# A change to a kernel

A Trainium2 kernel in raw Bass. Each change is traced through the code before it is run; then its result is given, and at the end why.

## The inputs

From the reference program:

~~~python
D_MODEL = 1024
BATCH = 1
SEQ = 256
DEPTH = 2
DEC_BATCH = 8
DEC_SEQ = 4
PAST_LEN = 256
PAGE_SIZE = 128
N_HEADS = 8
HEAD_DIM = D_MODEL // N_HEADS
IDX_HEADS = 8
IDX_DIM = 64
IDX_TOPK = 256
IDX_QBLOCK = 64
ATTN_SCALE = HEAD_DIM ** -0.5
ATTN_SPLITS = (N_HEADS * HEAD_DIM,
               2 * N_HEADS * HEAD_DIM,
               3 * N_HEADS * HEAD_DIM,
               3 * N_HEADS * HEAD_DIM + IDX_HEADS * IDX_DIM,
               3 * N_HEADS * HEAD_DIM + IDX_HEADS * IDX_DIM + IDX_DIM)
ATTN_IN = 3 * N_HEADS * HEAD_DIM + IDX_HEADS * IDX_DIM + IDX_DIM + IDX_HEADS
GM_CHUNK = 128
GM_WIDTH = D_MODEL
GM_GROUPS = 8
GM_GROUP_DIM = GM_WIDTH // GM_GROUPS
D_FF = 2816
N_EXPERTS = 8
TOP_K_EXPERTS = 2
D_FF_EXPERT = 3584
N_ATTN_LAYERS = (DEPTH + 1) // 2
N_GMLP_LAYERS = DEPTH // 2
EPS = 1e-6
NEG = -1e30
kernel_name = 'dsa_gmlp_hybrid_step'
~~~

The reference program's inputs, by name, type and shape:

~~~text
x_prompt: float32 [1, 256, 1024]
x_sample: float32 [8, 4, 1024]
cache_k: float32 [1, 20, 128, 8, 128]
cache_v: float32 [1, 20, 128, 8, 128]
cache_kidx: float32 [1, 20, 128, 64]
page_table: int32 [8, 2]
norm_mix: float32 [2, 1024]
norm_ffn: float32 [2, 1024]
attn_w_in: float32 [1, 1024, 3656]
attn_g_q: float32 [1, 128]
attn_g_k: float32 [1, 128]
attn_g_kidx: float32 [1, 64]
attn_w_out: float32 [1, 1024, 1024]
gm_w_in: float32 [1, 1024, 2048]
gm_ln_g: float32 [1, 1024]
gm_ln_b: float32 [1, 1024]
gm_w_s: float32 [1, 8, 128, 128]
gm_b_s: float32 [1, 8, 128]
gm_w_out: float32 [1, 1024, 1024]
ffn_w_gate: float32 [1, 1024, 2816]
ffn_w_up: float32 [1, 1024, 2816]
ffn_w_down: float32 [1, 2816, 1024]
moe_w_router: float32 [1, 1024, 8]
moe_w_gate: float32 [1, 8, 1024, 3584]
moe_w_up: float32 [1, 8, 1024, 3584]
moe_w_down: float32 [1, 8, 3584, 1024]
~~~

## The kernel

This version passes the check below. Parts that the changes do not touch are left out, as marked.

~~~python
import itertools
from contextlib import ExitStack
import concourse.bass as bass
from concourse import mybir
from concourse.alu_op_type import AluOpType as ALU
F32 = mybir.dt.float32
F32R = mybir.dt.float32r
I32 = mybir.dt.int32
ACT = mybir.ActivationFunctionType
AX = mybir.AxisListType
P = 128
D = 1024
KD = D // P
NP = 256
NSEQ, TS = 8, 4
NS = NSEQ * TS
T = NP + NS
ROWS = [P, P, NS]
H, HD = 8, 128
IH, ID = 8, 64
PAST = 256
PAGES = PAST // P
WS = PAST + TS
TOPK_P, TOPK_S = 64, 65
DFF, DFE = 2816, 3584
NFB = DFF // P
E = 8
CH = 512
NCH = DFE // CH
# ... lines 30 to 36 left out
MAXBLK = (T + P - 1) // P
ITEMS = E * MAXBLK
FAR = 1000.0
V_AT = 11
QU = 4
WRING = 4
NV = 5
WD = 3
GATE, UP, DOWN = range(3)
HALF = SLOT // 2
BODY = []
for _c in range(1, NCH + 1):
    BODY += [(GATE, _c), (UP, _c), (DOWN, _c - 1)]
LAST = BODY[:-3] + BODY[-1:]
PRO = [(GATE, 0), (UP, 0)]
PER_ITEM = len(BODY)
HI = 2 * PER_ITEM
HPRO = 2 * len(PRO)
# ... lines 55 to 58 left out
        self.banks, self.full_sem, self.freed_sem = banks, full, freed
        self.order, self.index = [], {}
    def add(self, name, consumer):
        self.index[name] = len(self.order)
        self.order.append(consumer)
    def ap(self, name):
        return self.banks[self.index[name] % len(self.banks)]
    def full(self, name):
        return self.full_sem, self.index[name] + 1
    def freed(self, name):
        n = self.index[name]
        who = self.order[n]
        return self.freed_sem[who], self.order[:n + 1].count(who)
    def free_sem(self, name):
        return self.freed_sem[self.order[self.index[name]]]
    def room(self, engine, name):
        n = self.index[name] - len(self.banks)
        if n >= 0:
            who = self.order[n]
            engine.wait_ge(self.freed_sem[who], self.order[:n + 1].count(who))
def build(nc, a, out):
    ctx = ExitStack()
    def sem(name):
        return ctx.enter_context(nc.semaphore(name))
    def sb(name, shape, dt=F32, stack=None):
        return (stack or ctx).enter_context(nc.sbuf_tensor(name, shape, dt))
    def both(name, shape, stack=None):
        with ExitStack() as under:
            bits12 = sb(name + "_r", shape, F32R, stack=under)
        return sb(name, shape, stack=stack), bits12
# ... lines 89 to 91 left out
    qix = sb("qix", [P, NSEQ, IH, TS], stack=idx)
    kisq = sb("kisq", [P, T], stack=idx)
    rls = sb("rls", [P, 2, WS], stack=idx)
# ... lines 95 to 105 left out
    iota = sb("iota", [P, P])
# ... lines 107 to 113 left out
    gT = sb("gT", [P, 35], stack=trunk)
    rt = sb("rt", [P, T], stack=trunk)
    rk = sb("rk", [P, 4], stack=trunk)
    early = ExitStack()
    hE, hE_r = both("hE", [P, KD, T], early)
# ... lines 119 to 132 left out
    kiT = sb("kiT", [P, T], stack=early)
# ... lines 134 to 173 left out
    kipT = sb("kipT", [P, NSEQ * PAGES, P], stack=early)
# ... lines 175 to 201 left out
    moe = ExitStack()
# ... lines 203 to 206 left out
    slot_of = sb("slot_of", [P, 3, ITEMS + 1], stack=moe)
    comb = sb("comb", [P, 3, ITEMS + 1], stack=moe)
    cnt_i = sb("cnt_i", [1, 1], I32, stack=moe)
    pick = sb("pick", [P, 3, P], F32R, stack=moe)
    pickT = sb("pickT", [P, 3 * P], F32R, stack=moe)
# ... lines 212 to 220 left out
    ysb, ysbh = both("ysbh", [P, D], moe)
    xgr, ysbl = both("ysbl", [P, D], moe)
    heTh = sb("heTh", [P, CH], F32R, stack=moe)
# ... lines 224 to 228 left out
    ex = sb("ex", [P, 3, E], stack=route)
    cden = sb("cden", [P, 3, 4], stack=route)
    pos = sb("pos", [P, 3, E], stack=route)
    cnt = sb("cnt", [P, 8], stack=route)
    route.close()
    heTl = sb("heTl", [P, CH], F32R, stack=moe)
    he = sb("he", [P, CH], stack=moe)
    xtok = sb("xtok", [P, 3, D], stack=moe)
# ... lines 237 to 239 left out
    wr = sb("wr", [P, KD, E], stack=router_only)
    wrg = sb("wrg", [P, KD, NS], stack=router_only)
# ... lines 242 to 248 stand in the diff
    mine = sb("mine", [P, 3, 2, 2, E], stack=moe)
    first = sb("first", [P, 3, E], stack=moe)
    row_at = sb("row_at", [P, 3, 2], I32, stack=moe)
    slots_from = sb("slots_from", [P, 2], I32, stack=moe)
    slots_to = sb("slots_to", [P, 2], I32, stack=moe)
    ss = sb("ss", [P, 2, 4], stack=moe)
    rtok = sb("rtok", [P, 4], stack=moe)
    moe.close()
    slot_rows = nc.dram_tensor("slot_rows", [ITEMS * P, 2], I32).ap()
    x_rows = nc.dram_tensor("x_rows", [T + P, D], F32).ap()
    z_rows = nc.dram_tensor("z_rows", [T + P, D], F32).ap()
    banks = [ctx.enter_context(nc.psum_tensor(f"bank{i}", [P, 512], F32)) for i in range(8)]
    a_full, a_act, a_dve = sem("a_full"), sem("a_act"), sem("a_dve")
    b_full, b_act, b_dve = sem("b_full"), sem("b_act"), sem("b_dve")
    A = Bank(banks[0:6], a_full, {"act": a_act, "dve": a_dve})
    B = Bank(banks[6:8], b_full, {"act": b_act, "dve": b_dve})
# ... lines 265 to 270 left out
    par_ok, kisq_ok, kiroot, kiT_ok, kip2_ok, kieps_ok = (sem(n) for n in ("par_ok", "kisq_ok", "kiroot", "kiT_ok", "kip2_ok", "kieps_ok"))
    hg_ready = sem("hg_ready")
    score_ok, masked, smask_ok, selw_ok = (sem(n) for n in ("score_ok", "masked", "smask_ok", "selw_ok"))
    qsq, qroot, qk_ok = (sem(n) for n in ("qsq", "qroot", "qk_ok"))
    neg_ok, exp_ok, p_ok = (sem(n) for n in ("neg_ok", "exp_ok", "p_ok"))
    kt_free, part_used = sem("kt_free"), sem("part_used")
    v_head, v_tail, v_used, o_used = (sem(n) for n in ("v_head", "v_tail", "v_used", "o_used"))
    pair_ok, stat_zero, stat_head = (sem(n) for n in ("pair_ok", "stat_zero", "stat_head"))
    qz_ok = sem("qz_ok")
    stored, kv_stored = sem("stored"), sem("kv_stored")
    ln_ok, lnroot, ws_ok, wsS_ok = (sem(n) for n in ("ln_ok", "lnroot", "ws_ok", "wsS_ok"))
    mk_ok, mix_ok, ln_bad = (sem(n) for n in ("mk_ok", "mix_ok", "ln_bad"))
    moe_zero, neg_m1, ex_ok, sel_ok, items_ok = (sem(n) for n in ("moe_zero", "neg_m1", "ex_ok", "sel_ok", "items_ok"))
    d_head, d_tail, p_tail, d_used = (sem(n) for n in ("d_head", "d_tail", "p_tail", "d_used"))
    h_head, h_tail, hh_head, hh_tail = (sem(n) for n in ("h_head", "h_tail", "hh_head", "hh_tail"))
    q_head, q_tail, q_used = sem("q_head"), sem("q_tail"), sem("q_used")
# ... lines 287 to 292 stand in the diff
        ("ss_zero", "ss_ok", "ssum_ok", "rroot", "uT_ok", "wrg_ok"))
    t_full, pg_full, ga_full, sc_full = (sem(n) for n in ("t_full", "pg_full", "ga_full", "sc_full"))
# ... lines 295 to 300 stand in the diff
        ("sg_ok", "he_ok", "heT_ok", "xg_ok", "pickT_ok", "y_ok", "pick_ok", "sc_ok"))
    SCORES = {3 + g: g for g in range(6)}
# ... lines 303 to 307 left out
        A.add(("xt", c), "dve")
    B.add(("ssq", 0), "act")
# ... lines 310 to 316 stand in the diff
    A.add("wrep", "dve")
    for n in range(16):
# ... lines 319 to 331 stand in the diff
            A.add(("vs", 1), "dve")
    B.add(("qkn", 15), "act")
    for half in range(2):
# ... lines 335 to 337 left out
        for half in range(2):
# ... lines 339 to 374 left out
    for half in range(2):
# ... lines 376 to 394 left out
    for half in range(2):
# ... lines 396 to 404 left out
    w_gi, w_go = a["gm_w_in"][0], a["gm_w_out"][0]
    Q0, K0, V0, QI0 = 0, H * HD, 2 * H * HD, 3 * H * HD
# ... lines 407 to 413 stand in the diff
    stream += [(("kp", i), A.full(("ktr", 4 * i + 3, 1))) for i in range(4)]
    stream += [(("vp", i), A.full(("ov", i, 1))) for i in range(4)]
    stream += [(("wo", i), A.full(("wo", 4 * i + 3))) for i in range(2)]
    for i in range(6):
        last = min(4 * i + 3, NFB - 1)
        stream += [(("fg", i), A.full(("fg", last))), (("fu", i), A.full(("fu", last)))]
    for half in range(2):
        for part in range(3):
# ... lines 422 to 436 left out
    for half in range(2):
# ... lines 438 to 441 left out
    for half in range(2):
        for part in range(3):
            quarters += [(("fd", half, part), "rows", q) for q in range(min(8, NFB - 8 * part) // 2)]
    for half in range(2):
# ... lines 446 to 468 left out
    def of_pair(g, pg, e, part, bank=None):
# ... lines 470 to 476 left out
    def arrival(i, g):
        s = expert_slot(g)
        return w_in[s], i * (16 * PER_ITEM // RING) + 16 * (base_count[s] + g // RING + 1)
    def hi_buf(n):
        return wqh[:, n % NH, :] if n else first_hi[:]
    def lo_buf(n):
        return wql[:, n % NH, :]
# ... lines 484 to 487 left out
    def half_of(g, h, ring=ring):
        return ring[expert_slot(g)][:, HALF * h:HALF * h + HALF]
# ... lines 490 to 506 left out
    o_y = out["y_prompt"][0], out["y_sample"].rearrange("b t d -> (b t) d")
# ... lines 508 to 515 left out
    def rows_of(pair, m):
        return pair[0][P * m:P * m + P, :] if m < 2 else pair[1]
    heTh2, heTl2 = (t[:, 0:4, :].rearrange("p k s -> p (k s)") for t in (xgh, xgl))
    block = ctx.enter_context(nc.Block())
    @block.sync
    def _(sp):
# ... lines 522 to 590 left out
        for g, (kind, c) in enumerate(PRO + BODY):
            if g < RING:
                sp.wait_ge(*stream[N0 + g - RING][1])
            else:
                sp.wait_ge(q_tail, U0 + 2 * (g - RING + 1))
            expert_tile(c // NCH, g, kind, c % NCH)
        sp.wait_ge(items_ok, 1)
        last_item = sp.value_load(cnt_i[0:1, 0:1], min_val=E - 1, max_val=ITEMS - 1)
        def expert_body(i, tiles):
            for t, (kind, c) in enumerate(tiles):
                g = len(PRO) + t
                sp.wait_ge(q_tail, i * HI + (U0 + 2 * (g - RING + 1)))
                expert_tile((i + c // NCH) % E, g, kind, c % NCH)
# ... lines 604 to 609 stand in the diff
        def link(ins):
            done[0] += 1
            ins.then_inc(pchain, 1)
            pool.wait_ge(pchain, done[0])
# ... lines 614 to 617 left out
        def select(t, op, fill, base, pattern, cm):
            return nc.gpsimd.affine_select(out=t, in_=t, compare_op=op, fill=fill, base=base, pattern=pattern,
                                           channel_multiplier=cm)
# ... lines 621 to 663 left out
        for part in range(2):
# ... lines 665 to 678 left out
        pool.wait_ge(*A.freed(("go", KD - 1)))
# ... lines 680 to 683 left out
        last = nc.gpsimd.memset(htok[2 * NS:P, 4, :].bitcast(F32), 0.0)
# ... lines 685 to 687 left out
        link(nc.gpsimd.tensor_scalar(ex[:], sel[:], 1.0, -NEG, ALU.subtract, ALU.mult))
        link(nc.gpsimd.tensor_tensor(ex[:], ex[:], lg[:, :, 0:E], ALU.add))
        pool.wait_ge(rroot, 2)
        link(nc.gpsimd.tensor_tensor(cden[:, 0:2, 0], r8[:, 0:2, 0], rtok[:, 0:2], ALU.mult))
        link(nc.gpsimd.tensor_tensor(cden[0:NS, 2, 0:1], r8[0:NS, 2, 0:1], rtok[0:NS, 2:3], ALU.mult))
# ... lines 693 to 715 stand in the diff
        for m in range(3):
            pool.dma_start(x_rows[P * m + P:P * m + P + ROWS[m], :], token_rows(m, 0).bitcast(F32)).then_inc(x_set, 16)
# ... lines 718 to 724 left out
        for m in range(3):
            pool.dma_start(z_rows[P * m + P:P * m + P + ROWS[m], :], xtok[0:ROWS[m], m, :]).then_inc(z_set, 16)
        pool.dma_start(z_rows[0:P, :], xtok[:, 0, :]).then_inc(z_in, 16)
# ... lines 728 to 749 left out
        parts = mine[:].rearrange("p m c k e -> p (m c k) e")
        for n in (4, 2, 1):
# ... lines 752 to 758 stand in the diff
                pool.indirect_dma_start(
                    out=slot_rows, in_=entry[0:ROWS[m], m, choice, :], in_offset=None,
                    out_offset=bass.IndirectOffsetOnAxis(ap=row_at[0:ROWS[m], m, choice:choice + 1], axis=0))\
# ... lines 762 to 771 left out
        def look_up(dst, item, landed):
            pool.sem_inc(looks, 1)
            pool.dma_start(dst[:], slots_of_item[bass.ds(item, 1), :, :].rearrange("o p c -> (o p) c"))\
                .then_inc(landed, 16)
        with pool.Fori(0, last_item) as i:
# ... lines 777 to 779 left out
            pool.wait_ge(ga_full, i * 2 + 2)
            pool.sem_inc(gathers, 1)
            pool.indirect_dma_start(out=xgr[:], out_offset=None, in_=x_rows,
                                    in_offset=bass.IndirectOffsetOnAxis(ap=slots_from[:, 0:1], axis=0)).then_inc(xg_in, 16)
# ... lines 784 to 788 left out
            pool.sem_inc(scatters, 1)
            pool.indirect_dma_start(out=z_rows, out_offset=bass.IndirectOffsetOnAxis(ap=slots_to[:, 0:1], axis=0),
# ... lines 791 to 798 stand in the diff
        done = [0]
        def link(ins):
            done[0] += 1
            ins.then_inc(achain, 1)
            act.wait_ge(achain, done[0])
        def copy(dst, src):
            return nc.scalar.activation(dst, src, ACT.Copy)
        def store(dst, src):
            nonlocal N_STORED
            N_STORED += 1
            act.dma_start(dst, src).then_inc(stored, 16)
        split = [0]
        def heads_before(stop):
            while split[0] < stop:
                n = split[0]
                act.wait_ge(*arrived_at[quarters[n][0]])
                ahead, first = (WRING, 0) if n < F0 else (WD, F0)
                if n >= first + ahead:
                    act.wait_ge(d_used, n - ahead + 1)
                copy(its_heads(n), in_tile(n)).then_inc(d_head, 1)
                split[0] += 1
# ... lines 820 to 843 left out
        nc.scalar.activation(hT[:, 4:8, :], xT[:, 4:8, :], ACT.Square).then_inc(sq_act, 1)
        act.wait_ge(zeros, 1)
        def take_qi(p):
            act.wait_ge(*A.full(("qi", p)))
# ... lines 848 to 852 left out
            last.then_inc(a_act, 1)
        take_qi(0)
        act.wait_ge(*B.full(("ssq", 0)))
        nc.scalar.activation(rt[:], B.ap(("ssq", 0))[:, 0:T], ACT.Sqrt, bias=epst[:, 0:1], scale=1.0 / D)\
          .then_inc(b_act, 1)
# ... lines 858 to 882 stand in the diff
                act.wait_ge(*A.full(("is", g)))
                nc.scalar.activation(rl[:, g, :], A.ap(("is", g))[:], ACT.Relu, scale=ID ** -0.5).then_inc(a_act, 1)
            elif n == V_AT:
                act.wait_ge(*A.full(("vs", 0)))
                copy(tok[:, 2, 0:CH], A.ap(("vs", 0))[:]).then_inc(a_act, 1)
        for n in range(17):
            if n < 16:
# ... lines 890 to 892 left out
                nc.scalar.activation(sq2[:, n % 2, :], A.ap(("qk", n))[:, 0:T], ACT.Square).then_inc(qsq, 1)
                heads_before(n + 1 + WRING)
            if n >= 1:
# ... lines 896 to 899 left out
                nc.scalar.activation(rt2[:, j % 2, :], B.ap(("qkn", j))[:, 0:T], ACT.Sqrt, bias=epst[:, 0:1],
                                     scale=1.0 / HD).then_inc(b_act, 1)
# ... lines 902 to 914 left out
        def exps(u, rows, nh, w):
            act.wait_ge(neg_ok, u + 1)
            for j in range(nh):
                last = nc.scalar.activation(sm[0:rows, u % 2, w * j:w * j + w], sm[0:rows, u % 2, w * j:w * j + w],
                                            ACT.Exp, bias=st[0:rows, 2 * (u % 2), j:j + 1], scale=SCALE,
                                            accum_out=st[0:rows, 2 * (u % 2) + 1, j:j + 1])
# ... lines 921 to 1017 left out
        nc.scalar.activation(rk[0:NS, 2:3], sums[0:NS, T + 2 * E:T + 2 * E + 1], ACT.Sqrt, bias=epst[0:NS, 0:1],
                             scale=1.0 / D)
        nc.scalar.activation(rt[:], sums[:, 0:T], ACT.Sqrt, bias=epst[:, 0:1], scale=1.0 / D).then_inc(b_act, 1)
        for half in range(2):
            heads_before(GV0 + QU * half + QU + WD)
            for m in range(3):
# ... lines 1024 to 1026 left out
                nc.scalar.activation(gv[0:r, m, CH * half:CH * half + CH], A.ap(("gv", m, half))[0:r, :], ACT.Gelu,
                                     scale=rk[0:r, m:m + 1]).then_inc(a_act, 1)
# ... lines 1029 to 1047 left out
        def half_squares(m, half):
            r = ROWS[m]
            out = xtok[0:r, m, CH:D] if half == 0 else squares[0:r, m, :]
            nc.scalar.activation(out, A.ap(("xo", m, half))[0:r, :], ACT.Square,
                                 accum_out=ss[0:r, half, m:m + 1]).then_inc(ss_ok, 1)
# ... lines 1053 to 1077 left out
        for half in range(2):
            if half:
                take_xtok(2, 1)
            for m in range(3):
                act.wait_ge(*A.full(("ho", m, half)))
                r = ROWS[m]
                nc.scalar.activation(token_rows(m, 0)[:, CH * half:CH * half + CH], A.ap(("ho", m, half))[0:r, :], ACT.Copy,
                                     scale=rtok[0:r, m:m + 1]).then_inc(hoh_ok, 1)
        GA_BANK = [banks[7], banks[1]]
        def take_gathered(bank, half):
            return copy(xgh[:, 4 * half:4 * half + 4, :], bank[:].rearrange("p (k s) -> p k s", k=4)).then_inc(xgh_ok, 1)
        def silu(i, c):
            nc.scalar.activation(he[:], banks[c % NCH % 2][:], ACT.Silu).then_inc(sg_ok, 1)
        def take_heT(i, c, dst):
            act.wait_ge(t_full, i * NCH + (c + 1))
# ... lines 1093 to 1108 stand in the diff
        act.wait_ge(items_ok, 1)
        last_item = act.value_load(cnt_i[0:1, 0:1], min_val=E - 1, max_val=ITEMS - 1)
        def act_body(i, tiles):
# ... lines 1112 to 1129 stand in the diff
                    act.wait_ge(ga_full, i * 2 + (half + 3))
                    take_gathered(GA_BANK[half], half)
            if not last:
                act.wait_ge(*after_half(i, halves - 1))
                act.wait_ge(to_in, i * 16 + 16)
            act.wait_ge(z_in, i * 16 + 16)
            for half in range(2):
# ... lines 1137 to 1139 left out
                elif last:
                    act.wait_ge(*after_half(i, halves - 1))
                if last:
                    copy(ysbh[:, part], banks[4 + half][:]).then_inc(yh_ok, 1)
                else:
                    nc.scalar.activation(ysb[:, part], banks[4 + half][:], ACT.Copy,
                                         scale=slots_to[:, 1:2].bitcast(F32))\
                        .then_inc(y_out, 1)
# ... lines 1148 to 1157 stand in the diff
        v = nc.vector
        done = [0]
        def link(ins):
            done[0] += 1
            ins.then_inc(chain, 1)
            dve.wait_ge(chain, done[0])
# ... lines 1164 to 1206 left out
        def take_qi(p):
# ... lines 1208 to 1213 left out
            last.then_inc(a_dve, 1)
# ... lines 1215 to 1220 left out
        for c in range(KD):
            v.tensor_tensor(hN[:, c, :], hE[:, c, :], rt[:], ALU.mult).then_inc(h_ready, 1)
        take_qi(3)
        dve.wait_ge(h_ready, KD)
        v.tensor_copy(hs[:], hN[:, :, NP:T]).then_inc(hs_ok, 1)
# ... lines 1226 to 1239 stand in the diff
        v.tensor_tensor(selw[:, 1, :], selm[:, 1, :], A.ap("wrep")[:, 0:NS], ALU.mult).then_inc(a_dve, 1)
        def take_sample_scores():
            dve.wait_ge(*A.full("isel"))
            v.tensor_copy(scs[:], A.ap("isel")[0:NS, 0:WS]).then_inc(a_dve, 1)
# ... lines 1244 to 1267 left out
        def rounds():
# ... lines 1269 to 1290 left out
            v.tensor_scalar(madd_s[:, PAST:PAST + NS], madd_s[:, PAST:PAST + NS], NEG, None, ALU.add).then_inc(mk_ok, 1)
            yield
        choosing = itertools.chain(scores(), rounds())
        for n in range(16):
            dve.wait_ge(*B.freed(("qkn", n)))
            link(v.reciprocal(rt2[:, n % 2, :], rt2[:, n % 2, :]))
# ... lines 1297 to 1303 stand in the diff
                v.tensor_copy(tok[:, 2, CH:D], A.ap(("vs", 1))[:]).then_inc(a_dve, 1)
            for _ in range(0 if n < 4 else 1 if n < 9 else 2):
# ... lines 1306 to 1308 left out
        for name, dst in (("v", tok), ("kt", ktok)):
            for m in range(3):
                r = ROWS[m]
                dve.wait_ge(*A.full((name, m, 1)))
                v.tensor_copy(dst[0:r, m, CH:D], A.ap((name, m, 1))[0:r, :]).then_inc(a_dve, 1)
        def softmax_in(u, rows, nh, w, bank, mask, freed=a_dve):
# ... lines 1315 to 1364 left out
        halves = []
# ... lines 1366 to 1418 left out
        for half in range(2):
# ... lines 1420 to 1492 left out
        def minus(dst, src, head):
            return v.tensor_tensor(dst, src, head.bitcast(F32), ALU.subtract)
        def tail(i, n):
            dve.wait_ge(q_head, i * HI + (n + 1))
            minus(lo_buf(n), half_of(n // 2, n % 2), hi_buf(n)).then_inc(q_tail, 1)
# ... lines 1498 to 1506 left out
        v.tensor_copy(lg[:, 0:2, 0:E], B.ap("rt")[:, 0:2 * E].rearrange("p (m e) -> p m e", m=2))
        v.tensor_copy(lg[0:NS, 2, 0:E], B.ap("rt")[0:NS, 2 * E:3 * E]).then_inc(b_dve, 1)
# ... lines 1509 to 1545 left out
        v.scalar_tensor_tensor(out=pos[:, 0:2, :], in0=B.ap("pos")[:, 0:2 * E].rearrange("p (m e) -> p m e", m=2),
                               scalar=FAR, in1=sel[:, 0:2, :], op0=ALU.add, op1=ALU.mult)
        v.scalar_tensor_tensor(out=pos[0:NS, 2, :], in0=B.ap("pos")[0:NS, 2 * E:3 * E], scalar=FAR, in1=sel[0:NS, 2, :],
                               op0=ALU.add, op1=ALU.mult).then_inc(b_dve, 1)
        v.tensor_copy(cnt[:, 0:E], B.ap("pos")[:, 3 * E:4 * E]).then_inc(cnt_ok, 1)
# ... lines 1551 to 1568 left out
        dve.wait_ge(many, 2)
        v.tensor_tensor(r8[0:1, 2, 7:8], r8[0:1, 2, 5:6], r8[0:1, 2, 6:7], ALU.add).then_inc(many, 1)
        rows_tail(2, 1)
# ... lines 1572 to 1581 stand in the diff
            part = slice(4 * half, 4 * half + 4)
            minus(xgl[:, part, :], bank[:].rearrange("p (k s) -> p k s", k=4), xgh[:, part, :]).then_inc(xg_ok, 1)
        def hidden(i, c):
            dve.wait_ge(sg_ok, i * NCH + (c + 1))
            v.tensor_tensor(he[:], he[:], banks[2 + c % NCH % 2][:], ALU.mult).then_inc(he_ok, 1)
        def heT_tails(i, c, low, high):
            dve.wait_ge(heTh_ok, i * NCH + (c + 1))
            minus(low, banks[6][:], high).then_inc(heT_ok, 1)
        gathered_tails(banks[6], 0, 1)
# ... lines 1591 to 1597 stand in the diff
        combine()
        dve.wait_ge(items_ok, 1)
        last_item = dve.value_load(cnt_i[0:1, 0:1], min_val=E - 1, max_val=ITEMS - 1)
        def dve_body(i, tiles):
            halves = 2 * len(tiles)
            last = tiles is LAST
            for p in range(3, halves if last else halves + 3):
                ends = last and p == halves - 2
# ... lines 1606 to 1616 stand in the diff
                if p == LAST_PICK and last:
                    dve.wait_ge(ga_full, 2)
# ... lines 1619 to 1621 left out
            for half in range(2 if last else 0):
                part = slice(CH * half, CH * half + CH)
                dve.wait_ge(yh_ok, half + 1)
                minus(ysbl[:, part], banks[4 + half][:], ysbh[:, part]).then_inc(y_ok, 1)
        GA_BANK = [banks[7], banks[1]]
        dve.wait_ge(late_ok, 1)
# ... lines 1628 to 1636 stand in the diff
        mm = nc.tensor.matmul
        tr = nc.tensor.transpose
        def weights(name):
# ... lines 1640 to 1651 left out
        def project(group, tile, col, ready, rhs=hT, k=KD, width=P, ncols=T):
            A.room(pe, group)
            for c in range(k):
                if ready is not None:
                    pe.wait_ge(ready[0], ready[1] + c)
                last = mm(A.ap(group)[0:width, 0:ncols], tile[:, c, col:col + width], rhs[:, c, 0:ncols],
                          start=(c == 0), stop=(c == k - 1))
            last.then_inc(a_full, 1)
# ... lines 1660 to 1686 left out
        def project_tokens_split(name, half, n0, tails, seen=None):
# ... lines 1688 to 1721 left out
        for p in range(4):
            project(("qi", p), w3("qi"), P * p, (hg_ready, 1) if p == 0 else None, hE)
            if p == 1:
                B.room(pe, ("ssq", 0))
                pe.wait_ge(sq_dve, 1)
                mm(B.ap(("ssq", 0))[:, 0:T], ones[:], hT[:, 0, :], start=True, stop=True).then_inc(b_full, 1)
        weights("kiwi")
        kw = w3("kiwi", SMALLW)
        A.room(pe, "wi")
        for m in range(2):
            for c in range(KD):
                mm(A.ap("wi")[:, IH * m:IH * m + IH], hE[:, c, P * m:P * m + P], kw[:, c, 2 * ID:SMALLW],
                   start=(c == 0), stop=(c == KD - 1))
        for c in range(KD):
# ... lines 1736 to 1742 stand in the diff
            for j in range(4):
                last = tr(A.ap(("kipt", q))[:, P * j:P * j + P],
                          kip[:, 4 * q + j, :, :].rearrange("p a d -> p (a d)"), ident[:])
            last.then_inc(a_full, 1)
        A.room(pe, "wrep")
        pe.wait_ge(*A.freed("wi"))
        pe.wait_ge(const, 2)
        mm(A.ap("wrep")[:, 0:NS], rep8[:], wiT[:], start=True, stop=True).then_inc(a_full, 1)
        B.room(pe, "kissq")
        pe.wait_ge(kieps_ok, 1)
        mm(B.ap("kissq")[:, 0:T], ident[:], kieps[:], start=True, stop=False)
# ... lines 1754 to 1780 stand in the diff
                    pe.wait_ge(*A.freed(("iss", g)))
                    last = mm(A.ap("isel")[0:NS, 0:WS], selw[:, g, :], rls[:, g, :], start=(g == 0), stop=(g == 1))
                last.then_inc(a_full, 1)
            if n in SCORES:
                g = SCORES[n]
# ... lines 1786 to 1793 left out
                last.then_inc(a_full, 1)
            if n == V_AT:
                pe.wait_ge(hs_ok, 1)
                for half in range(2):
                    A.room(pe, ("vs", half))
                    weights(("v", half))
                    for c in range(KD):
                        rows = slice(NS * (c % 4), NS * (c % 4) + NS)
# ... lines 1802 to 1814 left out
        for half in range(2):
# ... lines 1816 to 1830 left out
        def keys_dot(n):
# ... lines 1832 to 1836 left out
            for h in range(H):
                g, rows, q0 = h // 4, slice(NS * (h % 4), NS * (h % 4) + NS), NS * (NSEQ * h + b) - TS * b
# ... lines 1839 to 1848 left out
        for h in range(H):
            rows = slice(NS * (h % 4), NS * (h % 4) + NS)
# ... lines 1851 to 1953 left out
        for half in range(2):
# ... lines 1955 to 1974 left out
        for half in range(2):
# ... lines 1976 to 1999 left out
        def router(chunks):
            for c in chunks:
                pe.wait_ge(*A.freed(("go", c)))
            for c in chunks:
                rows = slice(NS * (c % 4), NS * (c % 4) + NS)
# ... lines 2005 to 2045 left out
        for m in range(4):
            r = ROWS[m] if m < 3 else P
            parts = list(range(min(m, 2) + 1)) if m < 3 else [0, 1, 2]
            for k in parts:
                kr = ROWS[k]
                left = upper[0:kr, 0:r] if k == m else ones[0:kr, 0:r]
# ... lines 2052 to 2055 left out
        def gather_columns(half, bank):
            for m, low in ((0, 0), (0, 1), (1, 0), (1, 1), (2, 0)):
# ... lines 2058 to 2061 left out
                rows = token_rows(m, low) if m < 2 else htok[:, 4, :]
# ... lines 2063 to 2066 left out
            last.then_inc(ga_full, 1)
        def turn_rows(half, bank):
            for j in range(4):
                c = 4 * half + j
# ... lines 2071 to 2080 stand in the diff
            w_h, w_l = hi_buf(n), lo_buf(n)
            if kind != DOWN:
                bank = banks[2 * kind + c % NCH % 2][:]
                for j in range(4):
                    k, part = 4 * h + j, slice(CH * j, CH * j + CH)
# ... lines 2086 to 2088 left out
            else:
# ... lines 2090 to 2093 left out
                for j, k in steps:
                    left = slice(P * (2 * h + j), P * (2 * h + j) + P)
# ... lines 2096 to 2114 left out
        for half in range(2):
# ... lines 2116 to 2122 left out
        def pe_body(i, tiles):
            last = tiles is LAST
            for p in range(2 * len(tiles)):
# ... lines 2126 to 2150 left out
                if p in TURN_ROWS and not last:
# ... lines 2152 to 2154 left out
                    else:
                        pe.wait_ge(sg_ok, i * NCH + 6)
                    turn_rows(half, (banks[7], banks[1])[half])
        with pe.Fori(0, last_item) as i:
# ... lines 2159 to 2169 stand in the diff
       "moe_w_up", "moe_w_down"]
OUTS = {
    "y_prompt": (1, NP, D), "y_sample": (NSEQ, TS, D),
    "k_prompt": (1, NP // P, P, H, HD), "v_prompt": (1, NP // P, P, H, HD), "kidx_prompt": (1, NP // P, P, ID),
    "k_sample": (1, NSEQ, TS, H, HD), "v_sample": (1, NSEQ, TS, H, HD), "kidx_sample": (1, NSEQ, TS, ID),
# ... lines 2175 to 2193 left out
~~~

## The check

Each version is built for the chip and then run in the instruction-level simulator with its race detector on. The run must end, and the outputs must be finite and agree with the reference within bounds. A version can fail by a data race, a semaphore race, a deadlock, NaN or inf, wrong values, a read of memory that it has not written, or a refusal by the build. The simulator fills memory that was never written with NaN and refuses most reads of bytes that still belong to an earlier tile.

## Change 1, to the kernel above

~~~diff
--- before.py
+++ after.py
@@ -242,7 +242,7 @@
     lgT = sb("lgT", [P, T], stack=router_only)
     router_only.close()
     wql = sb("wql", [P, NH, HALF], F32R, stack=moe)
-    empty = sb("empty", [P, ITEMS, 2], I32, stack=moe)
+    empty = sb("empty", [ITEMS, P, 2], I32, stack=moe)
     entry = sb("entry", [P, 3, 2, 2], I32, stack=moe)
     flat = sb("flat", [P, 3, E], stack=moe)
     ahead = sb("ahead", [P, 3, E], stack=moe)
@@ -287,6 +287,7 @@
     usq_ok, usum_ok, r_ok, rk_ok, silu_ok, prod_ok, gelu_ok = (sem(n) for n in
         ("usq_ok", "usum_ok", "r_ok", "rk_ok", "silu_ok", "prod_ok", "gelu_ok"))
     late_ok, cnt_ok, dup_ok, many = sem("late_ok"), sem("cnt_ok"), sem("dup_ok"), sem("many")
+    second_hi = sem("second_hi")
     y_half = sem("y_half")
     hs_ok = sem("hs_ok")
     ss_zero, ss_ok, ssum_ok, rroot, uT_ok, wrg_ok = (sem(n) for n in
@@ -295,6 +296,7 @@
     comb_ok, table_set, table_in, from_in, to_in, y_out = (sem(n) for n in
         ("comb_ok", "table_set", "table_in", "from_in", "to_in", "y_out"))
     x_set, z_set, xg_in, z_in, xtok_in = (sem(n) for n in ("x_set", "z_set", "xg_in", "z_in", "xtok_in"))
+    end_stored = sem("end_stored")
     gathers, scatters, looks = sem("gathers"), sem("scatters"), sem("looks")
     heTh_ok, xgh_ok, hoh_ok, yh_ok = (sem(n) for n in ("heTh_ok", "xgh_ok", "hoh_ok", "yh_ok"))
     sg_ok, he_ok, heT_ok, xg_ok, pickT_ok, y_ok, pick_ok, sc_ok = (sem(n) for n in
@@ -310,7 +312,7 @@
     for p in range(4):
         A.add(("qi", p), "act" if p % 2 == 0 else "dve")
     A.add("wi", "dve")
-    A.add("ki", "dve")
+    B.add("ki", "dve")
     B.add("kissq", "act")
     for q in range(4):
         A.add(("kipt", q), "act")
@@ -319,13 +321,14 @@
         A.add(("qk", n), "dve")
         if n:
             B.add(("qkn", n - 1), "act")
-        if n == 0:
+        if n == 1:
             A.add("kio", "act")
-            for g in range(2):
-                A.add(("iss", g), "act")
+            A.add(("iss", 0), "act")
         elif n == 2:
+            A.add(("iss", 1), "act")
+        elif n == 3:
             A.add("isel", "dve")
-        elif n in SCORES:
+        if n in SCORES:
             A.add(("is", SCORES[n]), "act")
         elif n == V_AT:
             A.add(("vs", 0), "act")
@@ -407,7 +410,7 @@
     KI0 = QI0 + IH * ID
     WI0 = KI0 + ID
     SMALLW = 2 * ID + IH
-    stream = [("qi", A.full(("qi", 3))), ("kiwi", A.full("ki"))]
+    stream = [("qi", A.full(("qi", 3))), ("kiwi", B.full("ki"))]
     stream += [(("q", i), A.full(("qk", 4 * i + 3))) for i in range(2)]
     stream += [(("k", i), A.full(("qk", 8 + 4 * i + 3))) for i in range(2)]
     stream += [(("v", i), A.full(("v", 2, i))) for i in range(2)]
@@ -604,6 +607,9 @@
         with sp.Fori(1, last_item) as i:
             expert_body(i, BODY)
         expert_body(last_item, LAST)
+        sp.wait_ge(sc_ok, 5)
+        sp.dma_start(o_y[1][:, 0:CH], xtok[0:NS, 2, 0:CH]).then_inc(end_stored, 16)
+        sp.wait_ge(end_stored, 16)
     @block.gpsimd
     def _(pool):
         done = [0]
@@ -693,23 +699,25 @@
         link(nc.gpsimd.tensor_scalar(cden[0:NS, 2, 0:1], cden[0:NS, 2, 0:1], -1.0, None, ALU.mult))
         nc.gpsimd.tensor_scalar(cden[:, 0:2, 0], cden[:, 0:2, 0], -1.0, None, ALU.mult).then_inc(neg_m1, 1)
         pool.wait_ge(neg_m1, 1)
+        pool.wait_ge(*arrival(0, 1))
+        pool.wait_ge(*A.freed(("go", KD - 1)))
+        nc.gpsimd.tensor_copy(hi_buf(2), half_of(1, 0)).then_inc(second_hi, 1)
+        pool.wait_ge(second_hi, 1)
+        pool.sem_inc(q_head, 1)
         nc.gpsimd.memset(comb[:], 0.0).then_inc(moe_zero, 1)
         nc.gpsimd.memset(empty[:].bitcast(F32), 0.0)
         link(nc.gpsimd.memset(pickT[:].bitcast(F32), 0.0))
         nc.gpsimd.iota(first[:], [[0, 3], [P, E]], base=0, channel_multiplier=0, allow_small_or_imprecise_dtypes=True)
-        nc.gpsimd.iota(empty[:, :, 0], [[0, ITEMS]], base=0, channel_multiplier=1)
+        nc.gpsimd.iota(empty[:, :, 0], [[1, P]], base=0, channel_multiplier=0)
         for choice in range(2):
             last = nc.gpsimd.iota(entry[:, :, choice, 0], [[P, 3]], base=P, channel_multiplier=1)
         link(last)
-        for q in range(4):
-            part = slice(q * ITEMS // 4, (q + 1) * ITEMS // 4)
-            pool.dma_start(slot_rows.rearrange("(i p) c -> p i c", p=P)[:, part, :], empty[:, part, :])\
-                .then_inc(table_set, 16)
+        pool.dma_start(slot_rows.rearrange("(i p) c -> i p c", p=P), empty[:]).then_inc(table_set, 16)
         pool.wait_ge(items_ok, 1)
-        for m in range(3):
-            r = ROWS[m]
-            for blk in range(1, MAXBLK):
-                last = nc.gpsimd.tensor_scalar(slot_of[0:r, m, E * blk:E * blk + E], pos[0:r, m, :], -FAR - P * blk, None, ALU.add)
+        for blk in range(1, MAXBLK):
+            nc.gpsimd.tensor_scalar(slot_of[:, 0:2, E * blk:E * blk + E], pos[:, 0:2, :], -FAR - P * blk, None, ALU.add)
+        for blk in range(1, MAXBLK):
+            last = nc.gpsimd.tensor_scalar(slot_of[0:NS, 2, E * blk:E * blk + E], pos[0:NS, 2, :], -FAR - P * blk, None, ALU.add)
         link(last)
         nc.gpsimd.tensor_copy(slot_of[NS:2 * NS, 2, E:ITEMS], slot_of[0:NS, 2, E:ITEMS]).then_inc(late_ok, 1)
         pool.wait_ge(hoh_ok, 6)
@@ -752,7 +760,7 @@
             two(parts[:, :, 0:n], parts[:, :, 0:n], parts[:, :, n:2 * n], ALU.add)
         nc.gpsimd.tensor_copy(row_at[:], mine[:, :, :, 0, 0])
         link(nc.gpsimd.tensor_copy(entry[:, :, :, 1].bitcast(F32), mine[:, :, :, 1, 0]))
-        pool.wait_ge(table_set, 16 * 4)
+        pool.wait_ge(table_set, 16)
         for m in range(3):
             for choice in range(2):
                 pool.sem_inc(looks, 1)
@@ -791,8 +799,11 @@
                                     in_=ysb[:], in_offset=None, compute_op=ALU.add).then_inc(z_in, 16)
         pool.wait_ge(z_in, last_item * 16 + 16)
         pool.sem_inc(scatters, 1)
-        for m in range(3):
-            pool.dma_start(xtok[0:ROWS[m], m, :], z_rows[P * m + P:P * m + P + ROWS[m], :]).then_inc(xtok_in, 16)
+        for m in range(2):
+            pool.dma_start(xtok[:, m, :], z_rows[P * m + P:P * m + 2 * P, :]).then_inc(xtok_in, 16)
+        for half in range(2):
+            pool.dma_start(xtok[NS * half:NS * half + NS, 2, 0:CH], z_rows[3 * P:3 * P + NS, CH * half:CH * half + CH])\
+                .then_inc(xtok_in, 16)
     @block.scalar
     def _(act):
         nonlocal N_STORED
@@ -858,25 +869,25 @@
         take_qi(2)
         act.wait_ge(sq_dve, 1)
         h_heads(h_ready, 0, hN)
-        heads_before(2)
-        act.wait_ge(*A.full("ki"))
-        nc.scalar.activation(kisq[:], A.ap("ki")[:, 0:T], ACT.Square).then_inc(kisq_ok, 1)
-        heads_before(3)
+        heads_before(WRING)
+        act.wait_ge(*B.full("ki"))
+        nc.scalar.activation(kisq[:], B.ap("ki")[:, 0:T], ACT.Square).then_inc(kisq_ok, 1)
         for q in range(4):
             act.wait_ge(*A.full(("kipt", q)))
             copy(kipT[:, 4 * q:4 * q + 4, :], A.ap(("kipt", q))[:].rearrange("p (a s) -> p a s", a=4)).then_inc(a_act, 1)
         act.wait_ge(*B.full("kissq"))
         nc.scalar.activation(rt[:], B.ap("kissq")[:, 0:T], ACT.Sqrt, scale=1.0 / P).then_inc(b_act, 1)
         def take_indexer(n):
-            if n == 0:
+            if n == 1:
                 act.wait_ge(*A.full("kio"))
                 kio = A.ap("kio")[:, 0:3 * P].rearrange("p (m d) -> p m d", m=3)
                 copy(kitok[:, 0:2, :], kio[:, 0:2, 0:ID])
                 copy(kitok[0:NS, 2, :], kio[0:NS, 2, 0:ID]).then_inc(a_act, 1)
-                for g in range(2):
-                    act.wait_ge(*A.full(("iss", g)))
-                    nc.scalar.activation(rls[:, g, :], A.ap(("iss", g))[:, 0:WS], ACT.Relu, scale=ID ** -0.5)\
-                      .then_inc(a_act, 1)
+            if n in (1, 2):
+                g = n - 1
+                act.wait_ge(*A.full(("iss", g)))
+                nc.scalar.activation(rls[:, g, :], A.ap(("iss", g))[:, 0:WS], ACT.Relu, scale=ID ** -0.5)\
+                  .then_inc(a_act, 1)
             elif n in SCORES:
                 g = SCORES[n]
                 act.wait_ge(h_tail, KD)
@@ -1093,16 +1104,17 @@
             copy(dst, banks[6][:]).then_inc(heTh_ok, 1)
         act.wait_ge(*B.full("rt"))
         head(0, 1)
-        for half in range(2):
-            act.wait_ge(ga_full, half + 1)
-            take_gathered(banks[6 + half], half)
-        for n in range(2, HPRO + 3):
+        act.wait_ge(ga_full, 1)
+        take_gathered(banks[6], 0)
+        act.wait_ge(neg_m1, 1)
+        for m in range(3):
+            nc.scalar.activation(ex[0:ROWS[m], m, :], ex[0:ROWS[m], m, :], ACT.Exp, bias=cden[0:ROWS[m], m, 0:1],
+                                 scale=rtok[0:ROWS[m], m:m + 1], accum_out=cden[0:ROWS[m], m, 1:2]).then_inc(ex_ok, 1)
+        act.wait_ge(ga_full, 2)
+        take_gathered(banks[7], 1)
+        act.wait_ge(*arrival(0, 1))
+        for n in range(3, HPRO + 3):
             head(0, n)
-            if n == HPRO:
-                act.wait_ge(neg_m1, 1)
-                for m in range(3):
-                    nc.scalar.activation(ex[0:ROWS[m], m, :], ex[0:ROWS[m], m, :], ACT.Exp, bias=cden[0:ROWS[m], m, 0:1],
-                                         scale=rtok[0:ROWS[m], m:m + 1], accum_out=cden[0:ROWS[m], m, 1:2]).then_inc(ex_ok, 1)
             if n == HPRO:
                 act.wait_ge(q_used, U0 + 2)
                 silu(0, 0)
@@ -1112,18 +1124,20 @@
             halves = 2 * len(tiles)
             last = tiles is LAST
             for p in range(3, halves if last else halves + 3):
+                if last and p == halves - 1:
+                    take_heT(i, NCH - 1, heTh2)
                 head(i, HPRO + p)
                 kind, c = BODY[p // 2 % PER_ITEM]
-                if p < halves and tiles[p // 2][0] == DOWN and (p % 2 == 0 or tiles[p // 2] == LAST[-1] and last):
+                if p < halves and p % 2 == 0 and tiles[p // 2][0] == DOWN:
                     c = tiles[p // 2][1]
-                    if c < NCH - 1 or not last or p % 2:
-                        take_heT(i, c, heTh2 if c == NCH - 1 and last else heTh[:])
                     if c < NCH - 1 or not last:
+                        take_heT(i, c, heTh[:])
                         act.wait_ge(*after_half(i, place(GATE, c + 1)))
                         silu(i, c + 1)
                 if p == TURN_PICK + 2 and last:
                     act.wait_ge(pg_full, 1)
-                    copy(pickT[:, 0:T], banks[7][:, 0:T]).then_inc(pickT_ok, 1)
+                    copy(pickT[:, 0:NP], banks[7][:, 0:NP])
+                    copy(pickT[:, NP + NS:NP + 2 * NS], banks[7][:, NP:T]).then_inc(pickT_ok, 1)
                 if p in TAKE and not last:
                     half = TAKE[p]
                     act.wait_ge(*after_half(i, place(UP, NCH - 1, half)))
@@ -1148,10 +1162,12 @@
         with act.Fori(0, last_item) as i:
             act_body(i, BODY)
         act_body(last_item, LAST)
-        for k in range(6):
-            m, part = k % 3, slice(CH * (k // 3), CH * (k // 3) + CH)
+        for k in range(4):
+            m, part = k % 2, slice(CH * (k // 2), CH * (k // 2) + CH)
             act.wait_ge(sc_ok, k + 1)
-            store(rows_of(o_y, m)[:, part], xtok[0:ROWS[m], m, part])
+            store(rows_of(o_y, m)[:, part], xtok[:, m, part])
+        act.wait_ge(sc_ok, 5)
+        store(o_y[1][:, CH:D], xtok[NS:2 * NS, 2, 0:CH])
         act.wait_ge(stored, 16 * N_STORED)
     @block.vector
     def _(dve):
@@ -1226,14 +1242,14 @@
         dve.wait_ge(*A.full("wi"))
         v.tensor_scalar(wi[:], A.ap("wi")[:, 0:2 * IH].rearrange("p (m h) -> p m h", m=2), IH ** -0.5, None, ALU.mult)
         v.tensor_scalar(wiT[:], A.ap("wi")[0:IH, 64:64 + NS], IH ** -0.5, None, ALU.mult).then_inc(a_dve, 1)
-        dve.wait_ge(*A.full("ki"))
+        dve.wait_ge(*B.full("ki"))
         for c in range(KD):
             dve.wait_ge(h_head, c + 1)
             v.tensor_tensor(hE_r[:, c, :], hN[:, c, :], hT_r[:, c, :].bitcast(F32), ALU.subtract).then_inc(h_tail, 1)
         dve.wait_ge(*B.freed("kissq"))
         link(v.reciprocal(rt[:], rt[:]))
-        v.scalar_tensor_tensor(out=kiT[:], in0=A.ap("ki")[:, 0:T], scalar=gT[:, 34:35], in1=rt[:],
-                               op0=ALU.mult, op1=ALU.mult).then_inc(a_dve, 1)
+        v.scalar_tensor_tensor(out=kiT[:], in0=B.ap("ki")[:, 0:T], scalar=gT[:, 34:35], in1=rt[:],
+                               op0=ALU.mult, op1=ALU.mult).then_inc(b_dve, 1)
         dve.wait_ge(*A.freed("wi"))
         dve.wait_ge(*A.full("wrep"))
         v.tensor_tensor(selw[:, 0, :], selm[:, 0, :], A.ap("wrep")[:, 0:NS], ALU.mult)
@@ -1297,7 +1313,7 @@
             dst, g = (qT, 32) if n < 8 else (kT, 33)
             v.scalar_tensor_tensor(out=dst[:, n % 8, :], in0=A.ap(("qk", n))[:, 0:T], scalar=gT[:, g:g + 1],
                                    in1=rt2[:, n % 2, :], op0=ALU.mult, op1=ALU.mult).then_inc(a_dve, 1)
-            if n == 2:
+            if n == 3:
                 take_sample_scores()
             if n == V_AT:
                 dve.wait_ge(*A.full(("vs", 1)))
@@ -1572,10 +1588,10 @@
         dve.wait_ge(many, 3)
         v.tensor_scalar(cnt_i[0:1, 0:1], r8[0:1, 2, 7:8], float(E - 1), None, ALU.add).then_inc(items_ok, 1)
         def add_back(i, k, bank):
-            m, half = k % 3, k // 3
+            m, half, r = (k % 2, k // 2, P) if k < 4 else (2, 0, 2 * NS)
             dve.wait_ge(sc_full, k + 1)
-            x = xtok[0:ROWS[m], m, CH * half:CH * half + CH]
-            v.scalar_tensor_tensor(out=x, in0=bank[0:ROWS[m], :], scalar=comb[0:ROWS[m], m, bass.ds(i, 1)],
+            x = xtok[0:r, m, CH * half:CH * half + CH]
+            v.scalar_tensor_tensor(out=x, in0=bank[0:r, :], scalar=comb[0:r, m, bass.ds(i, 1)],
                                    in1=x, op0=ALU.mult, op1=ALU.add).then_inc(sc_ok, 1)
         def gathered_tails(bank, half, n):
             dve.wait_ge(xgh_ok, n)
@@ -1591,7 +1607,11 @@
         tail(0, 1)
         gathered_tails(banks[7], 1, 2)
         for n in range(2, HPRO + 3):
-            tail(0, n)
+            if n == 2:
+                dve.wait_ge(second_hi, 1)
+                minus(lo_buf(n), half_of(1, 0), hi_buf(n)).then_inc(q_tail, 1)
+            else:
+                tail(0, n)
         dve.wait_ge(q_used, U0 + HPRO)
         hidden(0, 0)
         dve.wait_ge(moe_zero, 3)
@@ -1606,11 +1626,13 @@
                 if ends:
                     dve.wait_ge(*after_half(i, place(UP, NCH - 1)))
                     hidden(i, NCH - 1)
+                if last and p == halves - 1:
+                    heT_tails(i, NCH - 1, heTl2, heTh2)
                 tail(i, HPRO + p)
-                if p < halves and tiles[p // 2][0] == DOWN:
+                if p < halves and p % 2 == 0 and tiles[p // 2][0] == DOWN:
                     c = tiles[p // 2][1]
-                    if p % 2 == (1 if last and c == NCH - 1 else 0):
-                        heT_tails(i, c, *((heTl2, heTh2) if last and c == NCH - 1 else (heTl[:], heTh[:])))
+                    if c < NCH - 1 or not last:
+                        heT_tails(i, c, heTl[:], heTh[:])
                 if p % 6 == 0 and p >= 6 and not ends:
                     dve.wait_ge(*after_half(i, place(UP, p // 6)))
                     hidden(i, p // 6)
@@ -1628,9 +1650,10 @@
         dve.wait_ge(comb_ok, 1)
         with dve.Fori(0, last_item) as i:
             dve_body(i, BODY)
+        link(v.tensor_copy(comb[NS:2 * NS, 2, 1:ITEMS + 1], comb[0:NS, 2, 1:ITEMS + 1]))
         dve_body(last_item, LAST)
-        dve.wait_ge(xtok_in, 16 * 3)
-        for k in range(6):
+        dve.wait_ge(xtok_in, 16 * 4)
+        for k in range(5):
             add_back(last_item + 1, k, banks[END_BANK[k]])
     @block.tensor
     def _(pe):
@@ -1736,7 +1759,10 @@
             last = mm(A.ap("wi")[0:IH, 64:64 + NS], kw[:, c, 2 * ID:SMALLW], hE[:, c, NP:T],
                       start=(c == 0), stop=(c == KD - 1))
         last.then_inc(a_full, 1)
-        project("ki", kw, 0, None, hE)
+        B.room(pe, "ki")
+        for c in range(KD):
+            last = mm(B.ap("ki")[:, 0:T], kw[:, c, 0:P], hE[:, c, :], start=(c == 0), stop=(c == KD - 1))
+        last.then_inc(b_full, 1)
         pe.wait_ge(kip2_ok, 1)
         for q in range(4):
             A.room(pe, ("kipt", q))
@@ -1754,27 +1780,27 @@
         pe.wait_ge(kisq_ok, 1)
         mm(B.ap("kissq")[:, 0:T], ones[:], kisq[:], start=False, stop=True).then_inc(b_full, 1)
         def indexer(n):
-            if n == 0:
+            if n == 1:
                 A.room(pe, "kio")
-                pe.wait_ge(*A.freed("ki"))
+                pe.wait_ge(*B.freed("ki"))
                 for m in range(3):
                     last = tr(A.ap("kio")[0:ROWS[m], P * m:P * m + P], kiT[:, P * m:P * m + ROWS[m]], ident[:])
                 last.then_inc(a_full, 1)
                 pe.wait_ge(*A.freed(("qi", 2)))
                 pe.wait_ge(*A.freed(("qi", 3)))
-                for g in range(2):
-                    A.room(pe, ("iss", g))
-                    for j in range(4):
-                        b = 4 * g + j
-                        rows = A.ap(("iss", g))[NS * j:NS * j + NS, :]
-                        q = qix[:, b, :, :].rearrange("p h t -> p (h t)")
-                        pe.wait_ge(*A.freed(("kipt", b // 2)))
-                        mm(rows[:, 0:PAST], q, kipT[:, 2 * b:2 * b + 2, :].rearrange("p a s -> p (a s)"),
-                           start=True, stop=True)
-                        last = mm(rows[:, PAST:WS], q, kiT[:, NP + TS * b:NP + TS * b + TS], start=True, stop=True)
-                    last.then_inc(a_full, 1)
-                return
-            if n == 2:
+            if n in (1, 2):
+                g = n - 1
+                A.room(pe, ("iss", g))
+                for j in range(4):
+                    b = 4 * g + j
+                    rows = A.ap(("iss", g))[NS * j:NS * j + NS, :]
+                    q = qix[:, b, :, :].rearrange("p h t -> p (h t)")
+                    pe.wait_ge(*A.freed(("kipt", b // 2)))
+                    mm(rows[:, 0:PAST], q, kipT[:, 2 * b:2 * b + 2, :].rearrange("p a s -> p (a s)"),
+                       start=True, stop=True)
+                    last = mm(rows[:, PAST:WS], q, kiT[:, NP + TS * b:NP + TS * b + TS], start=True, stop=True)
+                last.then_inc(a_full, 1)
+            if n == 3:
                 A.room(pe, "isel")
                 pe.wait_ge(*A.freed("wrep"))
                 for g in range(2):
@@ -2071,10 +2097,14 @@
                 last = tr(bank[:, P * j:P * j + P], xgr[:, P * c:P * c + P], ident[:])
             last.then_inc(ga_full, 1)
         def scatter(k, bank):
-            m, half = k % 3, k // 3
+            m, half = k % 2, k // 2
             part, left = slice(CH * half, CH * half + CH), pickT[:, P * m:P * m + P]
             mm(bank[:], left, ysbh[:, part], start=True, stop=False)
             mm(bank[:], left, ysbl[:, part], start=False, stop=True).then_inc(sc_full, 1)
+        def scatter_samples(half, bank):
+            part, left = slice(CH * half, CH * half + CH), pickT[:, NP + NS * (1 - half):NP + NS * (1 - half) + 2 * NS]
+            mm(bank[0:2 * NS, :], left, ysbh[:, part], start=(half == 0), stop=False)
+            return mm(bank[0:2 * NS, :], left, ysbl[:, part], start=False, stop=(half == 1))
         def half_tile(i, n, kind, c, last_item=False):
             h = n % 2
             pe.wait_ge(q_tail, i * HI + (U0 + n + 1))
@@ -2159,11 +2189,14 @@
             pe_body(i, BODY)
         pe_body(last_item, LAST)
         pe.wait_ge(pickT_ok, 1)
-        for k in range(6):
-            pe.wait_ge(y_ok, k // 3 + 1)
-            scatter(k, banks[END_BANK[k]])
+        for half in range(2):
+            pe.wait_ge(y_ok, half + 1)
+            for m in range(2):
+                scatter(2 * half + m, banks[END_BANK[2 * half + m]])
+            last = scatter_samples(half, banks[END_BANK[4]])
+        last.then_inc(sc_full, 1)
     return ctx
-END_BANK = [0, 1, 2, 3, 6, 7]
+END_BANK = [0, 1, 2, 3, 6]
 INS = ["x_prompt", "x_sample", "cache_k", "cache_v", "cache_kidx", "page_table", "norm_mix", "norm_ffn",
        "attn_w_in", "attn_g_q", "attn_g_k", "attn_g_kidx", "attn_w_out", "gm_w_in", "gm_ln_g", "gm_ln_b",
        "gm_w_s", "gm_b_s", "gm_w_out", "ffn_w_gate", "ffn_w_up", "ffn_w_down", "moe_w_router", "moe_w_gate",
~~~

### Trace

1. The hunks in order.
 - `empty` becomes `[ITEMS, P, 2]`.
 - Semaphores `second_hi` and `end_stored` are new.
 - "ki" moves from ring A to ring B; `kio`, `iss`, `isel` move to n = 1, 1/2 and 3. `stream` follows "ki".
 - SP stores one half of the sample output.
 - Pool copies `hi_buf(2)`, increments `q_head`, loads the table with one DMA, and builds `slot_of` in another loop order.
 - `table_set` is waited at 16. `xtok` is loaded by four DMAs, sample halves in rows 0:32 and 32:64.
 - Act: `heads_before(WRING)`, "ki" in B, the exps earlier, heads from n = 3, last `take_heT` before its head, `pickT` in two copies, five stores.
 - DVE: "ki" in B, `isel` at n = 3, five `add_back`, n = 2 by `second_hi`, last `heT_tails` earlier, a `comb` copy.
 - PE: "ki" in B, `indexer`, `scatter_samples`, `END_BANK` of five.

2. `empty`: ITEMS = 8·3 = 24, so 24 partitions of 1024 bytes replace 128 of 192 bytes. The old iota gave the partition p at `[p, i]`; `[[1, P]]` with multiplier 0 gives p at `[i, p]`. The DRAM view `i p c` matches. One DMA adds 16 and the wait is 16. Growth is 832 bytes; the total cannot be formed.

3. Ring B: indices are ssq 0 (bank 6), ki 1 (bank 7), kissq 2 (bank 6), qkn0 3 (bank 7). PE issues ssq at p = 1, then ki, then kissq, so `b_full` reaches 1, 2, 3 in ring order. kissq's room needs ssq's `b_act`. qkn0's room needs ki's `b_dve`, incremented by the `kiT` instruction. Do Act and DVE read bank 7 together? Act squares it, `kisq_ok` lets PE finish kissq, Act roots that, and DVE reads ki only after `B.freed("kissq")`. Closed by that wait.

4. Ring A from wrep = w: qk0 +1, qk1 +2, kio +3, iss0 +4, qk2 +5, iss1 +6, qk3 +7, isel +8, is0 +9. With six banks qk3 needs qk0, isel needs qk1, is0 needs kio, and qk6 (+14) needs isel. PE at n = 3 issues isel then is0, matching the add order because `if n in SCORES` is now a separate test. DVE takes isel after freeing qk3, and the selection steps start at n = 4. PE needs iss1 freed by Act's n = 2. No cycle shows. Aliases of `rls` are left out.

5. `heads_before(WRING)`: n < 4 takes no `d_used` wait, only tile arrivals. The earlier heads of the same list were already awaited before ki; the exact list is left out. No cycle is visible.

6. Last chunk: LAST has 19 tiles, so halves = 38. At p = 36 nothing is taken for c = 6. At p = 37 Act does `take_heT`, then head n = 41; DVE does `heT_tails`, then tail n = 41. Could PE need tail 41 before turning `he`? Half n = 40 already consumes that heT, and tail 40 and `hidden` precede it at p = 36. So the turn cannot wait for n = 41.

7. Samples at the end: `pickT` columns 256:288 hold the memset zeros, 288:320 the sample pick, 320:384 zeros. Half 0 takes 288:352, filling rows 0:32 and adding zeros to rows 32:64; half 1 takes 256:320 and does the reverse. Only the first matmul starts, so bank 6 sums both. The Trainium skill's PSUM page has later matmuls accumulate where the bits are set, and banks 2 and 3 lie apart from bank 6. `sc_full` runs 1, 2 (half 0), 3, 4, 5 (half 1), and `add_back(4)` waits for 5.

8. `comb[NS:2 * NS, 2, 1:ITEMS + 1]` is copied from rows 0:32 with a link, one input, before `add_back` reads 64 rows. `xtok` rows 32:64 are written by the fourth DMA under a wait of 64. Act stores five pieces and SP one, each after the proper `sc_ok`; all output columns are covered.

9. Exps earlier: Act waits `neg_m1` before `take_gathered(banks[7], 1)`. Pool reaches `neg_m1` from `sel`, `lg`, `r8` and `rroot`, none shown waiting on xgh_ok 2. No cycle shows. The three exps still precede `combine`.

10. The new Pool work:
 `nc.gpsimd.tensor_copy(hi_buf(2), half_of(1, 0)).then_inc(second_hi, 1)`, then `pool.sem_inc(q_head, 1)`.
 Both operands are SBUF, so the engine may touch them. The source is held by `arrival(0, 1)`. Its ring slot is refilled at `q_tail` ≥ U0 + 4, after DVE's n = 2 and 3, hence after `second_hi`. PE reads `hi_buf(2)` after the `q_tail` from DVE's n = 2. The data path is ordered.

11. `q_head` now has two incrementing engines. Act adds for n = 0, 1, 3, 4 and on; Pool adds once. The DVE waits are `dve.wait_ge(q_head, i * HI + (n + 1))`: 2 for n = 1, 4 for n = 3, 5 for n = 4. Is Pool's increment ordered with them?
 - Wait 2: Pool's chain needs `sel`, `rroot`, the arrival and the freed go, none of which is `head(0, 1)`. Pool can therefore supply the second count while Act has not done n = 1. Yet DVE first passes `gathered_tails(banks[6], 0, 1)`, which waits `xgh_ok`; Act issues that copy after `head(0, 1)` on a strict-FIFO queue. So the data of n = 1 is in place, though Pool's count is still unordered with the wait.
 - Wait 4: the counts may be Act 0, 1, 3 plus Pool, or Act 0, 1, 3, 4 without Pool. DVE comes here after `second_hi`, but Pool's `sem_inc` follows its own wait on `second_hi`, so DVE is not ordered behind it.

12. Could another wait order Pool's increment before Act's later heads? Act waits `neg_m1`, which Pool raises before the copy, and `arrival(0, 1)`, which is a DMA. Neither covers `sem_inc`. The body of `head` and NH are left out. For Act's n = 3 and 4 a `q_used` wait there would lead at most back through DVE's n = 2 to `second_hi`, still short of the `sem_inc`. Any four of the possible counts include Act's n = 3, so values stay right; the semaphore does not have one fixed set of increments meeting the wait.

13. Correction on strength: the fault needs no wrong value, only a detector that objects to unordered increments from two engines. The kernel elsewhere splits `a_act` from `a_dve` and `b_act` from `b_dve`, so its intermediate waits in the rings count one engine. `q_head` no longer does.

14. Weighing: ring B, the sample scatter, the table and the last heT order all close. The open item is `pool.sem_inc(q_head, 1)`, unordered with the waits for 2 and 4 and with Act's increments. It would be met at `tail(0, 1)` or `tail(0, 3)`. If the detector accepts waits whose data is proved by other paths, the version passes. The forecast leans to a semaphore race on `q_head`.

Verdict before the run: it fails with a semaphore race (chance of passing: 42 in 100).

### Result

The version failed with a semaphore race.

~~~text
SemaphoreRace: Activation (I-2517) increments semaphore 180:q_head from 4 to 5 and is not ordered after DVE (I-4313)'s wait for it >= 4, which can be met by Pool (I-1349) (incremented it to 3) and also by this update: on hardware the wait may pass after either.
~~~

## Trying a fix

Step 11 found it: DVE's wait for 4 is the one in `tail(0, 3)`; Pool's 3 is `pool.sem_inc(q_head, 1)`, Activation's 4 to 5 its n = 4 head. `second_hi` already guards n = 2, so Pool's count can go, with DVE's later waits lowered by one.

~~~diff
--- before.py
+++ after.py
@@ -704,5 +704,4 @@
         nc.gpsimd.tensor_copy(hi_buf(2), half_of(1, 0)).then_inc(second_hi, 1)
         pool.wait_ge(second_hi, 1)
-        pool.sem_inc(q_head, 1)
         nc.gpsimd.memset(comb[:], 0.0).then_inc(moe_zero, 1)
         nc.gpsimd.memset(empty[:].bitcast(F32), 0.0)
@@ -1510,5 +1509,5 @@
             return v.tensor_tensor(dst, src, head.bitcast(F32), ALU.subtract)
         def tail(i, n):
-            dve.wait_ge(q_head, i * HI + (n + 1))
+            dve.wait_ge(q_head, i * HI + (n + 1 if n < 2 else n))
             minus(lo_buf(n), half_of(n // 2, n % 2), hi_buf(n)).then_inc(q_tail, 1)
         for m in range(KD):
~~~

Act alone raises `q_head`: n = 0 and 1 make 1 and 2, n = 3 makes 3, and each later head makes n, with HI more per item, so the lowered waits match. The Pool copy stays under `second_hi`. The risks are a left-out wait on `q_head` that still expects the extra count, which would deadlock, and a later fault in the new sample scatter or stores that the race hid. The count itself closes, so passing is more likely. Chance of passing: 77 in 100.

The patched version passed the check.

The run shows that the checker accepts the lowered waits and that no left-out wait deadlocked without the dropped count; the end sections passed too. It does not test either hunk alone, and the patched version was not run on a chip. The patch cures the fault: in the printed code only Act's heads are left to raise `q_head`. The body of `head` and its call for n = 0 are left out, so the try's count of Act's increments rests on unseen lines. Pool's copy and its `second_hi` stay, so nothing of the change's purpose is given up.

## Why change 1 failed

An increment that a wait did not count, but that can meet the wait in place of one that it counted, must be ordered after that wait or after the increments it counted; this is the checker's rule, as its message applies it. Act's n = 4 increment follows Act's own earlier ones, but it is ordered neither after Pool's increment nor after DVE's wait for 4. Before the change Act ran every head, so one engine's order kept the counts in line.

For the named wait a chip would likely read right data (not run), by the strict-FIFO Act queue in the Trainium skill's TensorE page, provided that the left-out `head` puts its count on the copy.

The trace in hindsight. The forecast was right. Step 11 decided it: its two sets for the wait for 4 fit the two updates that the message names, and step 12 tested the possible orderings. Recounted and right: 832 bytes of growth, the ring positions, halves = 38, `pickT` columns, `xtok_in` 64. Step 12 leaned on the left-out body of `head`; the message settles that nothing there ordered the two. Step 14 left open `tail(0, 1)` or `tail(0, 3)`: the report is of a wait for 4, which is the second, and step 11's doubt about the wait for 2 is not shown by the message. The ring, scatter and heT parts are unchanged in the patched version, which passed; step 5 and the `head` details rested on unseen lines.

To carry over. When one unit of a counted series moves to another engine, list for each wait on that series every set of increments that can reach its value. An increment that the wait did not count is safe when it is ordered after the wait or after the increments that the wait counted; a separate semaphore that orders the data need not order the count.
